# A change to a kernel

A Trainium2 kernel in raw Bass. Each change is traced through the code before it is run; then its result is given, and at the end why.

## The inputs

From the reference program:

~~~python
D_MODEL = 1024
BATCH = 1
SEQ = 256
DEPTH = 2
N_META = 16
CONV_GROUPS = 8
CONV_GROUP_DIM = 64
D_CONV = CONV_GROUPS * CONV_GROUP_DIM
CONV_WIDTH = 3
MLA_HEADS = 8
QK_NOPE = 64
QK_ROPE = 32
V_HEAD = 64
Q_LORA = 256
KV_LORA = 128
D_MLA = MLA_HEADS * V_HEAD
ROPE_BASE = 10000.0
Q_BLOCK = 128
NEG_INF = -1e30
D_FF = 2816
N_BRANCH = 2
ALPHA = (2 * DEPTH) ** 0.25
BETA = (8 * DEPTH) ** -0.25
LN_EPS = 1e-5
RMS_EPS = 1e-6
IN_SPLITS = (D_CONV, D_CONV, D_CONV, Q_LORA, KV_LORA, QK_ROPE, D_MODEL, D_MODEL)
D_IN = sum(IN_SPLITS)
CHUNK = 64
N_BRANCH_2 = 3
POOL_GROUPS = 4
POOL_GW = 128
POOL_W = POOL_GROUPS * POOL_GW
POOL_WINDOWS = (2, 4, 8, 16)
ML_HEADS = 4
ML_DH = 128
ML_W = ML_HEADS * ML_DH
CONV_W = 4
FOX_HEADS = 8
FOX_DH = 64
FOX_W = FOX_HEADS * FOX_DH
N_EXPERTS = 8
TOP_K = 2
D_FF_EXPERT = 3584
MOE_BLOCK = 128
NORM_EPS = 1e-6
IN_SIZES = (POOL_W, ML_W, ML_W, ML_W, ML_W, ML_HEADS, ML_HEADS, FOX_W, FOX_W, FOX_W, FOX_HEADS, N_BRANCH_2 * D_MODEL)
def setup_inputs(seed=0):
    out = dict(first_inputs(seed))
    for name, value in second_inputs(seed + 1).items():
        if name != "x":
            out[name + "_2"] = value
    return out
def setup_inputs(seed=0):
    import zlib
    import numpy as np
    out = dict(_drawn_inputs(seed))
    spreads = {}
    factors = {'mix_b_gate': 8.0,
     'q_norm_g': 8.0,
     'kv_norm_g': 6.786,
     'ml_b_i_2': 64.0,
     'moe_b_router_2': 3.671}
    for name, (base, spread) in spreads.items():
        noise = np.random.default_rng([zlib.crc32(name.encode()), seed]).standard_normal(out[name].shape)
        drawn = base * np.exp(spread * noise) if base else spread * noise
        out[name] = __import__('jax').numpy.asarray(drawn.astype(out[name].dtype))
    for name, factor in factors.items():
        out[name] = (out[name] * factor).astype(out[name].dtype)
    return out
~~~

## The kernel

This version passes the check below. Parts that the changes do not touch are left out, as marked.

~~~python
from contextlib import ExitStack
import numpy as np
import concourse.bass as bass
from concourse import mybir
F32 = mybir.dt.float32
F16 = mybir.dt.float16
BF16 = mybir.dt.bfloat16
U32 = mybir.dt.uint32
I32 = mybir.dt.int32
ALU = mybir.AluOpType
ACT = mybir.ActivationFunctionType
AX = mybir.AxisListType
P = 128
# ... lines 14 to 16 left out
META = 16
T1 = SEQ + META
T2 = SEQ
# ... lines 20 to 24 left out
EXPERTS = 8
# ... lines 26 to 33 left out
WS = 64.0
UNW = 1.0 / WS
# ... lines 36 to 44 left out
E_AHEAD = 3
# ... lines 46 to 49 left out
DOWN_UNITS = EC // 2
E_UNITS = UP_UNITS + DOWN_UNITS
assert E_UNITS % E_SLOTS == 0
# ... lines 53 to 58 stand in the diff
def schedule(rows, first, vec, act, gates, behind):
    out = {}
    sizes = [size for _, units, size, _, _, _ in rows for _ in range(units)] + behind
    at = 0
    for name, units, size, who, outputs, up in rows:
        out[name] = Phase(first + at, units, size, vec if who == "vec" else act, sizes[at + units:at + units + 2], gates)
# ... lines 65 to 67 left out
        gates += outputs if up else 0
    return out, first + at, vec, act, gates
# ... lines 70 to 127 left out
REST_OUT = {8: 0, 9: 1, "mean0": 2, 10: 3, "mean1": 4, 11: 5, 12: 6, 13: 7}
# ... lines 129 to 159 left out
def halves(banks):
    return banks.rearrange("p b (h t) -> p (b h) t", t=T2)
# ... lines 162 to 168 left out
def allocate(nc, ctx):
    k = Core()
    def sb(name, shape, dt):
        return ctx.enter_context(nc.sbuf_tensor(name, shape, dt))
    def sem(name):
        return ctx.enter_context(nc.semaphore(name))
# ... lines 175 to 178 left out
    k.x_hi = sb("x_hi", [P, KC, T1], F16)
    k.x_lo = sb("x_lo", [P, KC, T1], F16)
# ... lines 181 to 187 left out
    k.a_lo3 = ff[:, EC * P // 2:EC * P].bitcast(F16).rearrange("p (c t) -> p c t", t=P)
# ... lines 189 to 200 left out
    k.xt_hi = mix[:, 0:D].bitcast(F16).rearrange("p (b n) -> p b n", n=D)
    k.xt_lo = mix[:, D:2 * D].bitcast(F16).rearrange("p (b n) -> p b n", n=D)
    k.to_slot = mix[:, 2 * D:3 * D].bitcast(F16).rearrange("p (b e s) -> p b e s", b=2, s=P)
    at = 3 * D + (EXPERTS + 1) * T2 // 2
    k.to_token = mix[:, 3 * D:at].bitcast(F16).rearrange("p (e t) -> p e t", t=T2)
    k.d_hi = mix[:, at:at + D // 2].bitcast(F16)
    k.d_lo = mix[:, at + D // 2:at + D].bitcast(F16)
    at += D
    k.final_g = mix[:, at:at + D]
    k.zeros = mix[:, at + D:at + D + 256].bitcast(F16)
# ... lines 211 to 214 left out
    more16 = [ff[:, free + j * UNIT // 2:free + (j + 1) * UNIT // 2].bitcast(F16) for j in range(3)]
    more16.append(mix[:, at:at + UNIT // 2].bitcast(F16))
# ... lines 217 to 226 left out
    k.y_hi = sb("y_hi", [P, 3, 4, T1], F16)
    k.y_lo = sb("y_lo", [P, 3, 4, T1], F16)
    pa = sb("pa", [P, 4 * (T1 + 2)], F32)
    pb = sb("pb", [P, 4 * (T1 + 2)], F32)
    k.pa = pa[:, :].rearrange("p (c t) -> p c t", t=T1 + 2)
# ... lines 232 to 238 stand in the diff
    at += BUFS * T1
    k.pt = ff[:, at:at + 2 * 432].rearrange("p (b t) -> p b t", t=432)
    at = 16 * T2
# ... lines 242 to 263 left out
    k.rt = sb("rt", [P, 2, 8], F32)
    k.ga = sb("ga", [P, 2, EXPERTS], F32)
    k.gb = sb("gb", [P, 2, EXPERTS], F32)
# ... lines 267 to 272 stand in the diff
    k.more = sb("more", [P, 1], I32)
    k.slots = sb("slots", [P, P], F32)
    k.slot_col = sb("slot_col", [P, 1], F32)
# ... lines 276 to 281 left out
    k.ident = sb("ident", [P, P], F32)
# ... lines 283 to 286 left out
    k.ones = sb("ones", [P, P], F32)
# ... lines 288 to 298 left out
    k.eps = sb("eps", [P, 3], F32)
    k.warm = sb("warm", [P, 1], F32)
    k.ps = ctx.enter_context(nc.psum_tensor("ps", [P, 8, 512], F32))
# ... lines 302 to 388 left out
    k.xt_turned = sem("xt_turned")
    k.xt_hi_ready = sem("xt_hi_ready")
    k.xt_ready = sem("xt_ready")
    k.member_ready = sem("member_ready")
# ... lines 393 to 398 stand in the diff
    k.hi_gathered = sem("hi_gathered")
    k.lo_gathered = sem("lo_gathered")
    k.xe_hi_ready = sem("xe_hi_ready")
    k.xe_ready = sem("xe_ready")
    k.down_hi_ready = sem("down_hi_ready")
    k.down_ready = sem("down_ready")
    k.sum_added_to = sem("sum_added_to")
    k.all_added = sem("all_added")
    k.final_g_loaded = sem("final_g_loaded")
    k.final_std = sem("final_std")
# ... lines 409 to 415 stand in the diff
    k.cols2_ready = sem("cols2_ready")
    k.pe_steps = sem("pe_steps")
    k.sp_steps = sem("sp_steps")
# ... lines 419 to 535 left out
def act_program(act, k, i, out):
    def split(g, q, size):
# ... lines 538 to 544 left out
        act.activation(k.w_hi[:, s, 0:size], k.w32[:, s, 0:size], ACT.Copy, scale=WS).then_inc(k.hi_ready, 1)
    def unit_used(g, q):
        act.wait_ge(k.unit_done, q * SLOTS + (g + 1 + SLOTS))
    def up(phase, q, vec0, gates0, t, behind_norm=True, b0=None):
        def take_at(base):
            def take(trip, j, g, q):
# ... lines 551 to 553 left out
                act.activation(k.silu[:, j % 2, t], k.ps[:, 2 * (j % 2), t], ACT.Silu, scale=UNW).then_inc(k.silu_ready, 1)
# ... lines 555 to 602 left out
    def layer_norm(n, b0, q, following, last=False):
# ... lines 604 to 607 left out
        act.activation(k.std[:, 0, t], k.tmp[:, 1, t], ACT.Sqrt, bias=k.eps[:, 0:1]).then_inc(k.ln_std, 1)
        split(following + 2, q, UNIT)
        if last:
            for c in range(KC):
                act.wait_ge(k.ln_scaled, n * KC + (c + 1))
                act.activation(k.sq2[:, c, :], k.sq[:, c, META:T1], ACT.Square, bias=k.col[:, b0 + c:b0 + c + 1]).then_inc(k.rms_squared, 1)
# ... lines 614 to 621 left out
    def rms_square(c):
        act.activation(k.sq[:, c, 0:T2], k.h[:, c, META:T1], ACT.Square).then_inc(k.rms_squared, 1)
# ... lines 624 to 641 left out
    def rms_norm(n, following):
        act.wait_ge(k.rms_mean, n + 1)
        act.activation(k.tmp[:, 0, 0:T2], k.ps[:, 5, 0:T2], ACT.Sqrt, bias=k.eps[:, 1:2]).then_inc(k.rms_std, 1)
        if following is not None:
            if n:
                split(following.first + 2, 0, UNIT)
            for c in range(KC):
                act.wait_ge(k.rms_scaled, n * KC + c + 1)
                act.activation(k.x_hi[:, c, 0:T2], k.sq[:, c, 0:T2], ACT.Copy).then_inc(k.x_hi_ready, 1)
    def merge(phase, q, done0, t):
        def take(m):
# ... lines 653 to 656 left out
            act.activation(k.merged[:, m % 2, t], k.prod[:, m % 2, t], ACT.Copy, scale=0.5 * UNW).then_inc(k.merged_hi, 1)
# ... lines 658 to 663 left out
    def softmax_exp(b, queries, keys, pr=k.pr, sc=k.sc):
        act.activation(pr[0:queries, b, 0:keys], sc[0:queries, b, 0:keys], ACT.Exp, bias=k.stat[0:queries, b, 0:1],
                       accum_out=k.stat[0:queries, b, 1:2]).then_inc(k.exped, 1)
    def softmax_norm(b, queries, keys, pr=k.pr):
        act.activation(pr[0:queries, b, 0:keys], pr[0:queries, b, 0:keys], ACT.Copy, scale=k.stat[0:queries, b, 2:3]).then_inc(k.probs_ready, 1)
# ... lines 669 to 680 left out
    for l in range(DEPTH):
# ... lines 682 to 691 left out
        def take_vectors():
            act.wait_ge(k.vec_turned, l + 2)
            act.activation(k.gate_b[:, :], k.ps[:, 6, C1["gate_b"]:C1["gate_b"] + 16], ACT.Copy, scale=0.5)
            act.activation(k.col[:, :], k.ps[:, 6, 0:N1], ACT.Copy).then_inc(k.vec_ready, 1)
# ... lines 696 to 698 left out
        def take_columns(u, b):
            act.activation(k.mix1[:, 2 * u:2 * u + 2, :], k.ps[:, b:b + 2, 0:T1], ACT.Copy, scale=UNW).then_inc(k.act_evac, 1)
        win, mid, side = S1["win"], S1["mid"], S1["side"]
        for u in range(win.units):
# ... lines 703 to 710 left out
            if u == LAT_ROOT:
                act.wait_ge(k.lat_mean, l + 1)
                act.activation(k.std[:, 0, :], k.ps[:, 4, 0:T1], ACT.Sqrt, bias=k.eps[:, 1:2], scale=float(D) / 256)
                act.activation(k.std[:, 1, :], k.ps[:, 5, 0:T1], ACT.Sqrt, bias=k.eps[:, 1:2], scale=float(D) / 128).then_inc(k.lat_std, 1)
            if u == LAT_HI:
                act.wait_ge(k.lat_normed, l + 1)
                act.activation(k.y_hi[:, 2, 0:3, :], k.sq[:, 3:6, :], ACT.Copy).then_inc(k.lat_hi, 1)
# ... lines 718 to 725 left out
        for u in range(2):
            split(S1["uq"].first + u + AHEAD, q, (UNIT, S1["uk"].size)[u])
            for o in range(2):
                out_of(u, S1["uq"].first + u if o else None)
                h = 4 * u + 2 * o
                act.activation(k.qf[0:QK, h:h + 2, :], k.ps[0:QK, 2 * o:2 * o + 2, 0:T1], ACT.Copy, scale=UNW).then_inc(k.act_evac, 1)
# ... lines 732 to 735 left out
        for o in range(4):
            out_of(2 + o, S1["uk"].first if o == 3 else None)
            b = 2 * ((o + 1) % 2)
            act.activation(k.kf[0:NOPE, 2 * o:2 * o + 2, :], k.ps[0:NOPE, b:b + 2, 0:T1], ACT.Copy, scale=UNW).then_inc(k.act_evac, 1)
        split(side.first + 1, q, UNIT)
        for o in range(3):
            out_of(5 + o, S1["uv"].first if o == 2 else None)
            n = QB1[o][1]
            act.activation(k.vt1[0:n, o, :], k.ps[0:n, 2 * ((o + 1) % 2), :], ACT.Copy, scale=UNW).then_inc(k.act_evac, 1)
# ... lines 745 to 756 left out
        def copy_probs(h):
# ... lines 758 to 761 left out
            act.activation(k.pt[0:META, h % 2, 416:432], k.ps[0:META, 6 + h % 2, 416:432], ACT.Copy).then_inc(k.pt_ready, 1)
# ... lines 763 to 765 left out
        def pair_high(c):
            act.wait_ge(k.heads_summed, h0 + 2 * c + 2)
            act.activation(k.y_hi[:, 1, c, :], k.ps[:, 2 + c % 2, 0:T1], ACT.Copy).then_inc(k.y_hi_ready, 1)
# ... lines 769 to 806 left out
        last = l == DEPTH - 1
        down_norm(l * 3 + 2, S1["down2"], q, vec0, take_columns2 if last else None)
        layer_norm(l * 3 + 2, C1["ln_b"] + 2 * KC, q, L_UNITS, last)
    for l in range(DEPTH):
        s = S20 if l == 0 else S21
        rms_norm(2 * l, s["ml_qk"])
        def take_pairs(c0, turn=0):
            def take(trip, j, g, q):
                unit_used(g, q)
                b = 2 * ((j + turn) % 2)
                act.activation(k.mix2[:, c0 + 2 * j:c0 + 2 * j + 2, :], k.ps[:, b:b + 2, 0:T2], ACT.Copy, scale=UNW).then_inc(k.act_evac, 1)
# ... lines 818 to 823 left out
        def take_small(trip, j, g, q):
            unit_used(g, q)
            act.activation(k.gp[:, :, :], k.ps[:, 0:2, 0:16], ACT.Copy, scale=UNW).then_inc(k.act_evac, 1)
        over_units_ahead(act, s["small"], 0, split, take_small)
        def take_values(trip, j, g, q):
# ... lines 829 to 837 left out
            act.activation(k.vtok[:, :, 256 * j:256 * j + 256], k.ps[:, b:b + 2, 0:256], ACT.Copy, scale=UNW).then_inc(k.act_evac, 1)
# ... lines 839 to 841 left out
        act.activation(k.qkc[:, :, :], k.qkc[:, :, :], ACT.Silu).then_inc(k.qk_ready, 1)
# ... lines 843 to 850 left out
        def take_gated(u):
            unit_used(unit_of(u), 0)
            bank = 2 + (u if u < gated.units else REST_OUT[u]) % 2
            act.activation(k.mix2[:, 20 + 2 * u:22 + 2 * u, :], k.ps[:, bank, :].rearrange("p (c t) -> p c t", t=T2),
                           ACT.Tanh, scale=0.5 * UNW).then_inc(k.act_evac, 1)
# ... lines 856 to 864 left out
        def take_ml(pair):
            act.wait_ge(k.heads_summed, h0 + 6 + 2 * pair)
            sums = halves(k.ps[:, pair:pair + 1, :])
            act.activation(k.sq[:, 2 * pair:2 * pair + 2, 0:T2], sums, ACT.Square)
            act.activation(k.mix2[:, 4 + 2 * pair:6 + 2 * pair, :], sums, ACT.Copy).then_inc(k.ml_squared, 1)
        def take_mean(pair):
            act.wait_ge(k.ml_mean, 2 * l + pair + 1)
            bank = 2 + REST_OUT["mean%d" % pair] % 2
            act.activation(k.sq[:, 4 + 2 * pair:6 + 2 * pair, 0:T2], halves(k.ps[:, bank:bank + 1, :]),
                           ACT.Sqrt, bias=k.eps[:, 2:3], scale=4.0 * float(D) / P).then_inc(k.act_evac, 1)
        def fox_high(c):
            act.wait_ge(k.heads_summed, h0 + 2 * c + 2 + 4 * (c // 2))
            act.activation(k.y_hi[:, 2, c, 0:T2], k.ps[:, c % 2, 0:T2], ACT.Copy).then_inc(k.fox_hi, 1)
        def copy_probs(h):
# ... lines 879 to 881 left out
            act.activation(k.pt2[:, h % 2, :], k.ps[:, 6 + h % 2, 0:384], ACT.Copy).then_inc(k.pt_ready, 1)
# ... lines 883 to 929 left out
        act.activation(k.y_hi[:, 1, :, 0:T2], k.sq[:, 0:4, 0:T2], ACT.Copy).then_inc(k.ml_hi, 1)
# ... lines 931 to 937 left out
        if l == 0:
            up(s["up"], 0, 0, s["up"].gates, ALL2)
            down_squares(s["down"])
    act.dma_start(k.final_g, i["final_norm_g_2"].rearrange("(a n) -> a n", a=1).broadcast_to([P, D])).then_inc(k.final_g_loaded, 16)
    def expert_split(u, q):
        s = u % E_SLOTS
        act.wait_ge(k.e_loaded[s], q * (16 * E_UNITS // E_SLOTS) + (16 * (u // E_SLOTS) + 16))
        act.wait_ge(k.unit_done, q * E_UNITS + (E_FIRST + SLOTS + u + 1 - E_SLOTS))
        act.activation(k.e_hi[s], k.e_w32[s], ACT.Copy, scale=WS).then_inc(k.hi_ready, 1)
    act.activation(k.warm[:, :], k.eps[:, 0:1], ACT.Exp)
    act.wait_ge(k.unit_done, E_FIRST + SLOTS)
    for u in range(E_AHEAD):
# ... lines 950 to 960 stand in the diff
            b = u // 4 % 2
            if u < UP_UNITS and u % 4 == 1:
                act.wait_ge(k.unit_done, q * E_UNITS + (E_FIRST + SLOTS + u + 1))
# ... lines 964 to 969 stand in the diff
            if u == E_UNITS - 1:
                act.wait_ge(k.unit_done, q * E_UNITS + (E_FIRST + SLOTS + E_UNITS))
                act.wait_ge(k.sum_added_to, e + (r * (EXPERTS + 1) + 1))
                act.activation(k.d_hi, k.ps[:, 2:4, :].rearrange("p b n -> p (b n)"), ACT.Copy, scale=k.gate_now[:, 0:1]).then_inc(k.down_hi_ready, 1)
        expert_units(lambda u: expert_split(u, q), take, last)
    def moe_round(r):
# ... lines 976 to 983 stand in the diff
    moe_round(0)
    act.wait_ge(k.more_ready, 1)
# ... lines 986 to 990 left out
    for b in range(2):
        act.activation(k.squares[:, b, :], y[:, b, :], ACT.Square, accum_out=k.ms[:, b, 0:1])
    act.drain()
    act.activation(k.ms[:, :, 1], k.ms[:, :, 0], ACT.Sqrt, bias=k.eps[:, 1:2], scale=1.0 / D).then_inc(k.final_std, 1)
# ... lines 995 to 998 left out
def vec_program(vec, k, i, out):
    def split(g, q, size):
        s = g % SLOTS
        vec.wait_ge(k.hi_ready, q * SLOTS + (g + 1))
        vec.scalar_tensor_tensor(k.w_lo[:, s, 0:size], k.w32[:, s, 0:size], WS, k.w_hi[:, s, 0:size],
                                 ALU.mult, ALU.subtract).then_inc(k.parts_ready, 1)
# ... lines 1005 to 1008 left out
    def up(phase, q, gates0, t, factor):
        def take(trip, j, g, q):
            o, b = trip * SLOTS + j, j % 2
            vec.wait_ge(k.silu_ready, gates0 + o + (phase.gates + 1))
            vec.wait_ge(k.ff_ready, gates0 + o + (phase.gates + 1))
            vec.scalar_tensor_tensor(k.prod[:, b, t], k.silu[:, b, t], factor * UNW, k.ps[:, 2 * b + 1, t],
# ... lines 1015 to 1026 left out
    def center(n):
# ... lines 1028 to 1030 left out
        for c in range(EARLY):
            vec.tensor_tensor(k.h[:, c, t], k.h[:, c, t], shift, ALU.subtract).then_inc(k.ln_centered, 1)
# ... lines 1033 to 1054 left out
        over_units_ahead(vec, phase, q, split, take, loop=False)
# ... lines 1056 to 1082 left out
    def add_plain(m, acc):
        x = k.h[:, bass.ds(m, 1), META:T1]
        vec.scalar_tensor_tensor(x, acc[:, 0:T2].unsqueeze(1), UNW, x, ALU.mult, ALU.add).then_inc(k.vec_evac, 1)
# ... lines 1086 to 1091 left out
    def layer_norm(n, g0, b0, last=False):
# ... lines 1093 to 1098 left out
        vec.tensor_tensor(k.tmp[:, 1, cols], k.ps[:, 5, cols], k.tmp[:, 1, cols], ALU.subtract).then_inc(k.ln_spread, 1)
# ... lines 1100 to 1132 left out
    def softmax_max(b, queries, keys, sc=k.sc):
        vec.drain()
        vec.tensor_reduce(k.stat[0:queries, b, 0:1], sc[0:queries, b, 0:keys], AX.X, ALU.max, negate=True).then_inc(k.masked, 1)
# ... lines 1136 to 1146 left out
    vec.memset(k.eps[:, 2:3], 4.0 * RMS_EPS).then_inc(k.consts_set, 1)
# ... lines 1148 to 1158 left out
    for l in range(DEPTH):
# ... lines 1160 to 1166 left out
        def towards_latents(trip, j, g, q):
            u = trip * SLOTS + j
            if u == LAT_NORMED:
# ... lines 1170 to 1180 left out
                vec.tensor_tensor(k.kf[r, :, :], k.tmp[r, 0:1, :].broadcast_to([ROPE, HEADS1, T1]),
                                  k.tmp[r, 1:2, :].broadcast_to([ROPE, HEADS1, T1]), ALU.add).then_inc(k.k_full, 1)
            if u == LAT_LO:
                vec.wait_ge(k.lat_hi, l + 1)
                vec.tensor_tensor(k.y_lo[:, 2, 0:3, :], k.sq[:, 3:6, :], k.y_hi[:, 2, 0:3, :], ALU.subtract).then_inc(k.lat_ready, 1)
# ... lines 1186 to 1192 left out
        for n in range(2):
            vec.drain()
            vec.wait_ge(k.q_turned, l * 2 + n + 1)
            vec.tensor_tensor(k.sq[r, 0:4, :], k.ps[r, 4:8, 0:T1], k.sin[r, :].unsqueeze(1).broadcast_to([ROPE, 4, T1]), ALU.mult).then_inc(k.q_rot_used, 1)
# ... lines 1197 to 1206 left out
        def pair_low(c):
            vec.wait_ge(k.y_hi_ready, l * 4 + c + 1)
            vec.tensor_tensor(k.y_lo[:, 1, c, :], k.ps[:, 2 + c % 2, 0:T1], k.y_hi[:, 1, c, :], ALU.subtract).then_inc(k.y_ready, 1)
# ... lines 1210 to 1246 left out
    for l in range(DEPTH):
# ... lines 1248 to 1252 left out
        if l == 0:
            vec.tensor_scalar(k.pscale[:, :, :], k.col2[:, :, C2["pool_s"]:C2["pool_s"] + 4], UNW, None, ALU.mult).then_inc(k.consts_set, 1)
# ... lines 1255 to 1269 left out
        vec.tensor_tensor(k.gx[:, :, :], k.gp[:, :, :], k.gbias[:, l, :].unsqueeze(1).broadcast_to([P, 2, 16]), ALU.add).then_inc(k.small_ready, 1)
# ... lines 1271 to 1273 left out
        def beside_values(trip, j, g, q):
            conv(4 + j)
            if j == 1:
                vec.wait_ge(k.gate_ln, l + 1)
                vec.scalar_tensor_tensor(k.lf[:, :, :], k.gx[:, :, 4:16], 0.0, k.ge[:, :, 4:16], ALU.min, ALU.subtract).then_inc(k.lf_ready, 1)
# ... lines 1279 to 1293 left out
        vec.tensor_tensor(low, k.bias_rest, mid, ALU.subtract).then_inc(k.rows_ready, 1)
# ... lines 1295 to 1302 left out
        def ml_norm(bank, b, queries, keys):
            pr = k.pr2[:, b, 0:keys]
            vec.scalar_tensor_tensor(pr, k.ps[:, 4 + bank, 0:keys], float(P) ** -0.5, pr, ALU.mult, ALU.mult,
                                     accum_out=k.stat[:, b, 3:4]).then_inc(k.ml_weighed, 1)
# ... lines 1307 to 1329 left out
        def fox_low(c):
            vec.wait_ge(k.fox_hi, l * 4 + c + 1)
            vec.tensor_tensor(k.y_lo[:, 2, c, 0:T2], k.ps[:, c % 2, 0:T2], k.y_hi[:, 2, c, 0:T2],
                              ALU.subtract).then_inc(k.fox_parts, 1)
# ... lines 1334 to 1338 left out
        for n, (kind, h, j) in enumerate(ITEMS2):
# ... lines 1340 to 1357 left out
            if n == GROUP_AT[1] + 5:
# ... lines 1359 to 1361 left out
                vec.tensor_tensor(k.y_lo[:, 0, :, 0:T2], k.pa[:, :, 0:T2], k.y_hi[:, 0, :, 0:T2], ALU.subtract).then_inc(k.group_parts, 1)
# ... lines 1363 to 1376 left out
        vec.tensor_tensor(k.y_lo[:, 1, :, 0:T2], k.sq[:, 0:4, 0:T2], k.y_hi[:, 1, :, 0:T2], ALU.subtract).then_inc(k.ml_parts, 1)
# ... lines 1378 to 1397 left out
        def add_chunks(u):
            unit_used(g + u, 0)
            x, b = k.h[:, 2 * u:2 * u + 2, META:T1], 2 * (u % 2)
            vec.scalar_tensor_tensor(x, k.ps[:, b:b + 2, 0:T2], UNW, x, ALU.mult, ALU.add).then_inc(k.vec_evac, 1)
# ... lines 1402 to 1407 left out
        else:
            vec.memset(k.to_token[:, 0, :], 0.0)
# ... lines 1410 to 1413 left out
        x = k.h[:, 6:8, META:T1]
        vec.wait_ge(k.wo_half, DEPTH + l + 1)
        vec.scalar_tensor_tensor(x[:, 0, :], k.ps[:, 2, 0:T2], UNW, x[:, 0, :], ALU.mult, ALU.add).then_inc(k.wo_half_out, 1)
# ... lines 1417 to 1419 left out
        vec.scalar_tensor_tensor(x[:, 1, :], k.ps[:, 3, 0:T2], UNW, x[:, 1, :], ALU.mult, ALU.add).then_inc(k.vec_evac, 1)
# ... lines 1421 to 1425 left out
    def expert_split(u, q):
        s = u % E_SLOTS
        vec.wait_ge(k.hi_ready, q * E_UNITS + (E_FIRST + u + 1))
        vec.scalar_tensor_tensor(k.e_lo[s], k.e_w32[s], WS, k.e_hi[s], ALU.mult, ALU.subtract).then_inc(k.parts_ready, 1)
    expert_split(0, 0)
    vec.wait_ge(k.routed, 1)
    vec.tensor_tensor(k.lg[:, :, :], k.ps[:, 6:8, 0:EXPERTS],
                      k.rb[:, :].unsqueeze(1).broadcast_to([P, 2, EXPERTS]), ALU.add)
# ... lines 1434 to 1439 left out
    vec.tensor_tensor(k.rt[:, :, 0], k.top[:, :, 1], k.top[:, :, 0], ALU.subtract).then_inc(k.lg_ready, 1)
    vec.drain()
    vec.tensor_copy(k.topf[:, :, :], k.topi[:, :, :])
    vec.drain()
    for b in range(2):
        for n, dst in enumerate((k.ga, k.gb)):
# ... lines 1446 to 1451 stand in the diff
    vec.reciprocal(k.rt[:, :, 3], k.rt[:, :, 2])
    vec.drain()
    vec.tensor_tensor(k.rt[:, :, 4], k.rt[:, :, 1], k.rt[:, :, 3], ALU.mult)
    vec.drain()
# ... lines 1456 to 1495 stand in the diff
            if u < UP_UNITS and u % 4 == 3:
                vec.wait_ge(k.unit_done, q * E_UNITS + (E_FIRST + SLOTS + u + 1))
                vec.wait_ge(k.silu_ready, q * BLOCKS + (E_GATES + u // 4 + 1))
                vec.wait_ge(k.ff_ready, q * BLOCKS + (E_GATES + u // 4 + 1))
                vec.scalar_tensor_tensor(k.e_prod[:, b, :], k.e_silu[:, b, :], UNW, k.ps[:, 2 * b + 1, :],
# ... lines 1501 to 1506 stand in the diff
                                         ALU.mult, ALU.subtract).then_inc(k.down_ready, 1)
        expert_units(lambda u: expert_split(u, q), take, last)
    def moe_round(r):
        if r:
            vec.wait_ge(k.sum_added_to, r * (EXPERTS + 1))
            vec.memset(k.d_hi, 0.0)
# ... lines 1513 to 1523 stand in the diff
    with vec.If(more > 0):
        moe_round(1)
# ... lines 1526 to 1532 left out
def pool_program(pool, k, i, out):
    def up(phase, vec0, t, a_hi, a_lo, beside=None):
        def take(trip, j, g, q):
# ... lines 1536 to 1540 left out
            pool.tensor_tensor(a_lo[:, bass.ds(o, 1), t], k.prod[:, b:b + 1, t], a_hi[:, bass.ds(o, 1), t], ALU.subtract).then_inc(k.ff_ready, 1)
# ... lines 1542 to 1575 left out
    def merge(done0, t):
        for m in range(KC):
            pool.wait_ge(k.merged_hi, done0 + m + 1)
            pool.tensor_tensor(k.x_lo[:, m, t], k.merged[:, m % 2, t], k.x_hi[:, m, t], ALU.subtract).then_inc(k.merged_ready, 1)
# ... lines 1580 to 1603 left out
    for c in range(KC):
        pool.wait_ge(k.x_hi_ready, c + 1)
        pool.tensor_tensor(k.x_lo[:, c, :], k.h[:, c, :], k.x_hi[:, c, :], ALU.subtract).then_inc(k.x_ready, 1)
# ... lines 1607 to 1609 left out
    for l in range(DEPTH):
# ... lines 1611 to 1627 left out
        pool.tensor_copy(k.y_hi[:, 0, :, :], c_acc)
        pool.drain()
        pool.tensor_tensor(k.y_lo[:, 0, :, :], c_acc, k.y_hi[:, 0, :, :], ALU.subtract).then_inc(k.conv_ready, 1)
# ... lines 1631 to 1634 left out
    for l in range(DEPTH):
# ... lines 1636 to 1653 left out
        for n in range(4):
            src = (k.pb, k.pa)[n % 2]
            pool.tensor_tensor(src[:, n, z:z + T2], src[:, n, z:z + T2], k.mix2[:, n, :], ALU.subtract)
        pool.drain()
        for n in range(4):
            src = (k.pb, k.pa)[n % 2]
            pool.tensor_copy(k.y_hi[:, 0, n, 0:T2], src[:, n, z:z + T2])
        pool.drain()
        for n in range(4):
            src = (k.pb, k.pa)[n % 2]
            a = pool.tensor_tensor(k.y_lo[:, 0, n, 0:T2], src[:, n, z:z + T2], k.y_hi[:, 0, n, 0:T2], ALU.subtract)
        a.then_inc(k.pool_ready, 1)
        merge((DEPTH + l) * KC, ALL2)
        add_rms(2 * l + 1, 6)
# ... lines 1668 to 1673 stand in the diff
            prod = k.e_prod[:, b, :].rearrange("p (c s) -> p c s", s=P)
            pool.wait_ge(k.vec_evac, q * BLOCKS + (E_VEC + 2 + block + 1))
            pool.sem_inc(k.pool_steps, 1)
            pool.tensor_copy(k.a_hi3[:, rows, :], prod)
            pool.drain()
            pool.tensor_tensor(k.a_lo3[:, rows, :], prod, k.a_hi3[:, rows, :], ALU.subtract).then_inc(k.ff_ready, 1)
    def moe_round(r):
        with pool.Fori(0, EXPERTS) as e:
            expert(e + r * EXPERTS)
# ... lines 1683 to 1687 left out
def pe_program(pe, k, i, out):
    def parts(acc, w_hi, w_lo, x_hi, x_lo, first, last):
        pe.matmul(acc, w_hi, x_hi, start=first, stop=False)
        pe.matmul(acc, w_hi, x_lo, start=False, stop=False)
        return pe.matmul(acc, w_lo, x_hi, start=False, stop=last)
    def chain(acc, s, tiles, x_hi, x_lo, first=True, last=True):
# ... lines 1694 to 1704 left out
    def opening(phase, q, evac, evac0, x_hi, x_lo, t, chunk, n_step, kc_step, late=False, both=TOGETHER):
# ... lines 1706 to 1757 left out
    def up(phase, q, vec0, x_hi, x_lo, t, chunk, late=False):
# ... lines 1759 to 1768 left out
    def down(phase, q, vec0, gates, a_hi, a_lo, t, fc, behind=None):
        half = fc // 2
        def unit(trip, j, g, q):
            second = j % 2
            weights(g, q)
            pe.wait_ge(k.ff_ready, gates + (2 + (1 + second) * half))
# ... lines 1775 to 1781 left out
    def wide(phase, q, evac, evac0, x_hi, x_lo, t, chunk=None, behind=None, late=False, turn=0):
        before = 0
# ... lines 1784 to 1796 left out
    def add_mean(n, x, first=False, last=False):
        return pe.matmul(k.ps[:, 4, kept(n)], k.mean_w[:, :], x[:, kept(n)], start=first, stop=last)
    def add_var(n, x, first=False, last=False):
# ... lines 1800 to 1850 left out
    def rms_sum(x, first=False, last=False):
# ... lines 1852 to 1882 left out
    for l in range(DEPTH):
# ... lines 1884 to 1887 left out
        pe.transpose(k.ps[:, 6, 0:N1], k.rows[:, :], k.ident[0:N1, 0:N1]).then_inc(k.vec_turned, 1)
# ... lines 1889 to 1901 left out
        x_hi, x_lo = k.y_hi[:, 2], k.y_lo[:, 2]
# ... lines 1903 to 1939 left out
        for b, (first, n, _) in enumerate(QB1):
# ... lines 1941 to 2027 left out
    x_hi, x_lo = k.x_hi[:, :, 0:T2], k.x_lo[:, :, 0:T2]
    for l in range(DEPTH):
# ... lines 2030 to 2065 left out
        def gated_half(u, half):
            early = u < gated.units
            g = gated.first + u if early else rest.first + u - gated.units
            bank = 2 + (u if early else REST_OUT[u]) % 2
# ... lines 2070 to 2183 left out
        def branch2(trip, j, g, q):
# ... lines 2185 to 2187 left out
            for n in range(3):
# ... lines 2189 to 2194 left out
                a = chain(k.ps[:, b + n // 2, 256 * (n % 2):256 * (n % 2) + 256], st, [(n * 512 + c * P, P, c) for c in range(4)],
                          k.y_hi[:, n, :, 0:T2], k.y_lo[:, n, :, 0:T2])
# ... lines 2197 to 2199 left out
        if l == 0:
            up(s["up"], 0, 0, x_hi, x_lo, ALL2, normed((3 * DEPTH + 2 * l + 1) * KC))
            down(s["down"], 0, 0, s["up"].gates, k.a_hi2, k.a_lo2, ALL2, FC)
    for c in range(KC):
        pe.wait_ge(k.rms_scaled, (2 * DEPTH - 1) * KC + c + 1)
        for t in range(2):
            a = pe.matmul(k.ps[:, 6 + t, 0:EXPERTS], k.sq[:, c, t * P:(t + 1) * P], k.wr[:, c, :], start=c == 0, stop=c == KC - 1)
    a.then_inc(k.routed, 1)
# ... lines 2208 to 2238 stand in the diff
        pe.wait_ge(k.down_ready, added)
        stand_alone()
        for t in range(2):
            for x in (k.d_hi, k.d_lo):
                for n in range(2):
                    a = pe.matmul(y[:, t * D + n * BLOCK:t * D + (n + 1) * BLOCK],
# ... lines 2245 to 2251 stand in the diff
        pe.wait_ge(k.xe_ready, q + 1)
        stand_alone()
        def expert_weights(u):
            pe.wait_ge(k.parts_ready, q * E_UNITS + (E_FIRST + SLOTS + u + 1))
        for u in range(UP_UNITS):
            s, block, second = u % E_SLOTS, u // 4, u % 2
            bank = 2 * (block % 2) + u // 2 % 2
# ... lines 2259 to 2261 left out
            for c in range(BLOCK_CHUNKS):
                for kc in range(half):
                    w = slice(kc * BLOCK + c * P, kc * BLOCK + (c + 1) * P)
                    a = parts(k.ps[:, bank, c * P:(c + 1) * P], k.e_hi[s][:, w], k.e_lo[s][:, w],
# ... lines 2266 to 2273 stand in the diff
            expert_weights(u)
            if d == 0:
                pe.wait_ge(k.vec_evac, q * BLOCKS + (E_VEC + 2 + BLOCKS - 1))
# ... lines 2277 to 2286 left out
            if u == HI_GATHERED and not last:
                pe.wait_ge(k.vec_evac, q * BLOCKS + (E_VEC + 2 + BLOCKS))
                stand_alone()
                gather(k.xt_hi, e + 1).then_inc(k.hi_gathered, 1)
            if u == LO_GATHERED and not last:
                pe.wait_ge(k.xe_hi_ready, q + 2)
                stand_alone()
                gather(k.xt_lo, e + 1).then_inc(k.lo_gathered, 1)
    def gather_first(r):
        gather(k.xt_hi, 0).then_inc(k.hi_gathered, 1)
# ... lines 2297 to 2316 stand in the diff
        expert(r, EXPERTS - 1, last=True)
        add_expert(r * (EXPERTS + 1) + EXPERTS + 1, EXPERTS)
    moe_round(0)
# ... lines 2320 to 2383 left out
~~~

## The check

Each version is built for the chip and then run in the instruction-level simulator with its race detector on. The run must end, and the outputs must be finite and agree with the reference within bounds. A version can fail by a data race, a semaphore race, a deadlock, NaN or inf, wrong values, a read of memory that it has not written, or a refusal by the build. The simulator fills memory that was never written with NaN and refuses most reads of bytes that still belong to an earlier tile.

## Change 1, to the kernel above

~~~diff
--- before.py
+++ after.py
@@ -53,6 +53,8 @@
 HI_GATHERED, HI_TAKEN, LO_GATHERED, LO_TAKEN = UP_UNITS + 2, UP_UNITS + 3, UP_UNITS + 6, UP_UNITS + 7
 SUM_ADDED = 1
 SPREAD = (4, 0)
+RANKS_SPREAD, RANKS_TAKEN, GATES_SUMMED, GATES_TAKEN, SUM_BEGUN = 1, 3, 9, 11, 15
+GATE_SCALE = 2.0 ** 14
 class Phase:
     def __init__(self, first, units, size, base, after, gates):
         self.first, self.units, self.size, self.base, self.after, self.gates = first, units, size, base, after, gates
@@ -232,7 +234,6 @@
     k.pb = pb[:, :].rearrange("p (c t) -> p c t", t=T1 + 2)
     k.e_silu = pa[:, 0:2 * BLOCK].rearrange("p (b n) -> p b n", n=BLOCK)
     k.e_prod = pb[:, 0:2 * BLOCK].rearrange("p (b n) -> p b n", n=BLOCK)
-    k.scratch = k.y_hi[:, :, :, :].rearrange("p a c t -> p (a c t)")[:, 0:EXPERTS * T2].rearrange("p (e t) -> p e t", t=T2)
     at = 2 * n
     k.sc = k.sq[:, 4:4 + BUFS, :]
     k.pr = ff[:, at:at + BUFS * T1].rearrange("p (b t) -> p b t", t=T1)
@@ -267,6 +268,9 @@
     k.gates = sb("gates", [P, 2, EXPERTS], F32)
     k.member = sb("member", [P, 2, EXPERTS], F32)
     k.sel = sb("sel", [P, 2, EXPERTS], F32)
+    k.sel16 = sb("sel16", [P, 2, EXPERTS], F16)
+    k.gates16 = sb("gates16", [P, 2, EXPERTS, 2], F16)
+    k.ident16 = sb("ident16", [P, P], F16)
     k.slot_gate = sb("slot_gate", [P, EXPERTS], F32)
     k.gate_now = sb("gate_now", [P, 1], F32)
     k.most = sb("most", [P, 1], F32)
@@ -393,6 +397,11 @@
     k.rank_summed = sem("rank_summed")
     k.sel_ready = sem("sel_ready")
     k.sel_spread = sem("sel_spread")
+    k.first_marked = sem("first_marked")
+    k.slots_marked = sem("slots_marked")
+    k.gates_split = sem("gates_split")
+    k.gates_summed = sem("gates_summed")
+    k.ident16_made = sem("ident16_made")
     k.choice_ready = sem("choice_ready")
     k.more_ready = sem("more_ready")
     k.slots_ready = sem("slots_ready")
@@ -409,7 +418,6 @@
     k.row_ready = sem("row_ready")
     k.lg_ready = sem("lg_ready")
     k.lg_exped = sem("lg_exped")
-    k.gate_spread = sem("gate_spread")
     k.stored = sem("stored")
     k.rows2_loaded = sem("rows2_loaded")
     k.cols2_turned = sem("cols2_turned")
@@ -950,11 +958,15 @@
         expert_split(u, 0)
     act.wait_ge(k.lg_ready, 1)
     act.activation(k.rt[:, :, 1], k.rt[:, :, 0], ACT.Exp).then_inc(k.lg_exped, 1)
-    act.wait_ge(k.xt_turned, 1)
-    act.activation(k.xt_hi[:, :, :], k.ps[:, 0:4, :].rearrange("p (b c) n -> p b (c n)", b=2), ACT.Copy).then_inc(k.xt_hi_ready, 1)
-    def take_gathered(n):
+    act.activation(k.warm[:, :], k.eps[:, 0:1], ACT.Silu)
+    for t in range(2):
+        act.wait_ge(k.xt_turned, t + 1)
+        act.activation(k.xt_hi[:, t, :], k.ps[:, 2 * t:2 * t + 2, :].rearrange("p b n -> p (b n)"), ACT.Copy).then_inc(k.xt_hi_ready, 1)
+    def gathered(bank):
+        return k.ps[:, bank:bank + 2, :].rearrange("p b (c s) -> p (b c) s", s=P)
+    def take_gathered(n, bank=0):
         act.wait_ge(k.hi_gathered, n + 1)
-        act.activation(k.x_hi[:, :, 0:P], k.ps[:, 0:2, :].rearrange("p b (c s) -> p (b c) s", s=P), ACT.Copy).then_inc(k.xe_hi_ready, 1)
+        act.activation(k.x_hi[:, :, 0:P], gathered(bank), ACT.Copy).then_inc(k.xe_hi_ready, 1)
     def expert(r, e, last):
         q = e + r * EXPERTS
         def take(u):
@@ -964,6 +976,7 @@
                 act.wait_ge(k.vec_evac, q * BLOCKS + (E_VEC + 2 + u // 4 - 1))
                 act.activation(k.e_silu[:, b, :], k.ps[:, 2 * b, :], ACT.Silu, scale=UNW).then_inc(k.silu_ready, 1)
             if u == UP_UNITS:
+                act.wait_ge(k.slots_ready, r + 1)
                 act.activation(k.gate_now[:, :], k.slot_gate[:, bass.ds(e, 1)], ACT.Copy)
             if u == HI_TAKEN and not last:
                 take_gathered(q + 1)
@@ -976,8 +989,12 @@
         if r:
             for u in range(E_AHEAD):
                 expert_split(u, r * EXPERTS)
-        take_gathered(r * EXPERTS)
-        act.wait_ge(k.slots_ready, r + 1)
+        if r:
+            take_gathered(r * EXPERTS)
+        else:
+            take_gathered(0, SPREAD[0])
+            act.wait_ge(k.lo_gathered, 1)
+            act.activation(k.x_lo[:, :, 0:P], gathered(SPREAD[0] + 2), ACT.Copy).then_inc(k.xe_ready, 1)
         with act.Fori(0, EXPERTS - 1) as e:
             expert(r, e, last=False)
         expert(r, EXPERTS - 1, last=True)
@@ -1446,6 +1463,16 @@
             vec.tensor_scalar(dst[:, b, :], k.eidx[:, :], k.topf[:, b, n:n + 1], None, ALU.is_equal)
     vec.drain()
     vec.tensor_tensor(k.member[:, :, :], k.ga[:, :, :], k.gb[:, :, :], ALU.add).then_inc(k.member_ready, 1)
+    vec.wait_ge(k.rank_summed, 1)
+    ranks = k.ps[:, 5, 0:2 * EXPERTS].rearrange("p (b e) -> p b e", e=EXPERTS)
+    vec.tensor_tensor(k.sel[:, :, :], k.member[:, :, :], ranks, ALU.mult)
+    vec.tensor_tensor(k.sel16[:, :, :], k.member[:, :, :], ranks, ALU.mult).then_inc(k.sel_ready, 1)
+    vec.drain()
+    def mark(e, r):
+        for b in range(2):
+            a = vec.tensor_scalar(k.to_slot[:, b, e, :], k.slots[:, :], float(P * r), k.sel[:, b, e:e + 1], ALU.add, ALU.is_equal)
+        return a
+    mark(0, 0).then_inc(k.first_marked, 1)
     vec.wait_ge(k.lg_exped, 1)
     vec.tensor_scalar(k.rt[:, :, 2], k.rt[:, :, 1], 1.0, None, ALU.add)
     vec.drain()
@@ -1456,40 +1483,35 @@
     for b in range(2):
         vec.tensor_scalar(k.ga[:, b, :], k.ga[:, b, :], k.rt[:, b, 3:4], None, ALU.mult)
     vec.drain()
-    for b in range(2):
-        vec.scalar_tensor_tensor(k.gates[:, b, :], k.gb[:, b, :], k.rt[:, b, 4:5], k.ga[:, b, :], ALU.mult, ALU.add)
-    vec.wait_ge(k.rank_summed, 1)
-    vec.tensor_tensor(k.sel[:, :, :], k.member[:, :, :], k.ps[:, 5, 0:2 * EXPERTS].rearrange("p (b e) -> p b e", e=EXPERTS), ALU.mult).then_inc(k.sel_ready, 1)
-    def dispatch(r):
-        first = SPREAD[r]
-        spread = halves(k.ps[:, first:first + 4, :])
+    for t in range(2):
+        if t == 1:
+            for b in range(2):
+                vec.scalar_tensor_tensor(k.gates[:, b, :], k.gb[:, b, :], k.rt[:, b, 4:5], k.ga[:, b, :], ALU.mult, ALU.add)
+        vec.wait_ge(k.xt_hi_ready, t + 1)
+        a = vec.tensor_tensor(k.xt_lo[:, t, :], k.ps[:, 2 * t:2 * t + 2, :].rearrange("p b n -> p (b n)"), k.xt_hi[:, t, :], ALU.subtract)
+    a.then_inc(k.xt_ready, 1)
+    vec.tensor_scalar(k.gates16[:, :, :, 0], k.gates[:, :, :], GATE_SCALE, None, ALU.mult)
+    vec.drain()
+    vec.scalar_tensor_tensor(k.gates16[:, :, :, 1], k.gates[:, :, :], GATE_SCALE, k.gates16[:, :, :, 0], ALU.mult, ALU.subtract).then_inc(k.gates_split, 1)
+    def take_ranks(r):
+        vec.wait_ge(k.sel_spread, r + 1)
+        vec.tensor_scalar(k.to_token[:, 1:1 + EXPERTS, :], halves(k.ps[:, SPREAD[r]:SPREAD[r] + 4, :]), -float(P * r), k.slot_col[:, 0:1],
+                          ALU.add, ALU.is_equal).then_inc(k.choice_ready, 1)
+    def take_gates(r):
+        sums = k.ps[:, SPREAD[r], :]
+        vec.wait_ge(k.gates_summed, r + 1)
+        vec.tensor_reduce(k.slot_gate[:, :], sums[:, 0:2 * EXPERTS].rearrange("p (e n) -> p e n", n=2), AX.X, ALU.add)
+        if r == 0:
+            vec.tensor_reduce(k.most[:, :], sums[:, 2 * EXPERTS:3 * EXPERTS], AX.X, ALU.max)
         vec.drain()
-        for b in range(2):
-            for e in range(EXPERTS):
-                vec.tensor_scalar(k.to_slot[:, b, e, :], k.slots[:, :], float(P * r), k.sel[:, b, e:e + 1], ALU.add, ALU.is_equal)
         if r == 0:
-            vec.wait_ge(k.xt_hi_ready, 1)
-            vec.tensor_tensor(k.xt_lo[:, :, :], k.ps[:, 0:4, :].rearrange("p (b c) n -> p b (c n)", b=2), k.xt_hi[:, :, :], ALU.subtract).then_inc(k.xt_ready, 1)
-        vec.wait_ge(k.sel_spread, r + 1)
-        if r == 0:
-            vec.tensor_reduce(k.most[:, :], spread, AX.XY, ALU.max)
-        vec.tensor_scalar(k.to_token[:, 1:1 + EXPERTS, :], spread, -float(P * r), k.slot_col[:, 0:1], ALU.add, ALU.is_equal).then_inc(k.choice_ready, 1)
-        if r == 0:
-            vec.drain()
             vec.tensor_scalar(k.more[:, :], k.most[:, :], float(P), None, ALU.is_gt).then_inc(k.more_ready, 1)
-            take_gathered(r * EXPERTS)
-            expert_split(1, 0)
-        vec.wait_ge(k.gate_spread, r + 1)
-        for e in range(EXPERTS):
-            a = vec.scalar_tensor_tensor(k.scratch[:, e, :], k.to_token[:, 1 + e, :], UNW, spread[:, e, :],
-                                         ALU.mult, ALU.mult, accum_out=k.slot_gate[:, e:e + 1])
-        a.then_inc(k.slots_ready, 1)
-        if r == 1:
-            take_gathered(r * EXPERTS)
+        vec.tensor_scalar(k.slot_gate[:, :], k.slot_gate[:, :], UNW / GATE_SCALE, None, ALU.mult).then_inc(k.slots_ready, 1)
+        vec.drain()
     def take_gathered(n):
         vec.wait_ge(k.lo_gathered, n + 1)
         vec.tensor_copy(k.x_lo[:, :, 0:P], k.ps[:, 0:2, :].rearrange("p b (c s) -> p (b c) s", s=P)).then_inc(k.xe_ready, 1)
-    def expert(r, e, last):
+    def expert(r, e, last, first=False):
         q = e + r * EXPERTS
         def take(u):
             b = u // 4 % 2
@@ -1501,6 +1523,10 @@
                                          ALU.mult, ALU.mult).then_inc(k.vec_evac, 1)
             if u == LO_TAKEN and not last:
                 take_gathered(q + 1)
+            if first and u == RANKS_TAKEN:
+                take_ranks(0)
+            if first and u == GATES_TAKEN:
+                take_gates(0)
             if u == E_UNITS - 1:
                 vec.wait_ge(k.down_hi_ready, q + 1)
                 vec.scalar_tensor_tensor(k.d_lo, k.ps[:, 2:4, :].rearrange("p b n -> p (b n)"), k.slot_gate[:, bass.ds(e, 1)], k.d_hi,
@@ -1513,11 +1539,19 @@
             vec.memset(k.d_lo, 0.0).then_inc(k.down_ready, 1)
             for u in range(E_AHEAD):
                 expert_split(u, r * EXPERTS)
-        dispatch(r)
-        if not r:
-            expert_split(E_AHEAD - 1, 0)
-        with vec.Fori(0, EXPERTS - 1) as e:
-            expert(r, e, last=False)
+            for e in range(EXPERTS):
+                mark(e, r)
+            take_ranks(r)
+            take_gates(r)
+            take_gathered(r * EXPERTS)
+            with vec.Fori(0, EXPERTS - 1) as e:
+                expert(r, e, last=False)
+        else:
+            for u in range(1, E_AHEAD):
+                expert_split(u, 0)
+            expert(0, 0, last=False, first=True)
+            with vec.Fori(1, EXPERTS - 1) as e:
+                expert(0, e, last=False)
         expert(r, EXPERTS - 1, last=True)
     moe_round(0)
     more = vec.value_load(k.more[0:1, 0:1], min_val=0, max_val=1)
@@ -1668,6 +1702,12 @@
         if l == 0:
             up(s["up"], 0, ALL2, k.a_hi2, k.a_lo2)
             add_rms(2, 7)
+    pool.tensor_copy(k.ident16[:, :], k.ident[:, :]).then_inc(k.ident16_made, 1)
+    pool.wait_ge(k.sel_ready, 1)
+    for e in range(1, EXPERTS):
+        for b in range(2):
+            a = pool.tensor_scalar(k.to_slot[:, b, e, :], k.slots[:, :], k.sel[:, b, e:e + 1], None, ALU.is_equal)
+    a.then_inc(k.slots_marked, 1)
     def expert(q):
         for block in range(BLOCKS):
             b, rows = block % 2, slice(block * BLOCK_CHUNKS, (block + 1) * BLOCK_CHUNKS)
@@ -2208,31 +2248,40 @@
     for t in range(2):
         for c in range(KC):
             a = pe.transpose(k.ps[:, 2 * t + c // 4, (c % 4) * P:(c % 4 + 1) * P], k.sq[:, c, t * P:(t + 1) * P], k.ident[:, :])
-    a.then_inc(k.xt_turned, 1)
+        a.then_inc(k.xt_turned, 1)
     pe.wait_ge(k.member_ready, 1)
     pe.matmul(k.ps[:, 5, 0:EXPERTS], k.tri[:, :], k.member[:, 0, :], start=True, stop=True)
     pe.matmul(k.ps[:, 5, EXPERTS:2 * EXPERTS], k.ones[:, :], k.member[:, 0, :], start=True, stop=False)
     pe.matmul(k.ps[:, 5, EXPERTS:2 * EXPERTS], k.tri[:, :], k.member[:, 1, :], start=False, stop=True).then_inc(k.rank_summed, 1)
-    pe.wait_ge(k.sel_ready, 1)
     def start_experts_sum():
         pe.wait_ge(k.zeros_set, 1)
         for b in range(4):
             pe.matmul(k.ps[:, 4 + b, :], k.zeros[:, 0:P], k.zeros, start=True, stop=False)
         for t in range(2):
             for c in range(KC):
-                pe.matmul(k.ps[:, 4 + 2 * t + c // 4, (c % 4) * P:(c % 4 + 1) * P], k.h[:, c, META + t * P:META + (t + 1) * P], k.ident[:, :],
-                          start=False, stop=False)
-    def spread_columns(x, first):
+                a = pe.matmul(k.ps[:, 4 + 2 * t + c // 4, (c % 4) * P:(c % 4 + 1) * P], k.h[:, c, META + t * P:META + (t + 1) * P], k.ident[:, :],
+                              start=False, stop=False)
+        return a
+    def spread_ranks(r):
         for e in range(EXPERTS):
             for t in range(2):
-                a = pe.matmul(k.ps[:, first + e // 2, (e % 2) * T2 + t * P:(e % 2) * T2 + (t + 1) * P],
-                              x[:, t, e:e + 1].broadcast_to([P, P]), k.ident[:, :], start=True, stop=True)
-        return a
+                a = pe.matmul(k.ps[:, SPREAD[r] + e // 2, (e % 2) * T2 + t * P:(e % 2) * T2 + (t + 1) * P],
+                              k.sel16[:, t, e:e + 1].broadcast_to([P, P]), k.ident16[:, :], start=True, stop=True)
+        a.then_inc(k.sel_spread, 1)
+    def sum_gates(r):
+        pe.wait_ge(k.choice_ready, r + 1)
+        for e in range(EXPERTS):
+            for t in range(2):
+                a = pe.matmul(k.ps[:, SPREAD[r], 2 * e:2 * e + 2], k.to_slot[:, t, e, :], k.gates16[:, t, e, :], start=t == 0, stop=t == 1)
+        if r == 0:
+            for t in range(2):
+                a = pe.matmul(k.ps[:, SPREAD[r], 2 * EXPERTS:3 * EXPERTS], k.ones[:, :], k.member[:, t, :], start=t == 0, stop=t == 1)
+        a.then_inc(k.gates_summed, 1)
     y = k.ps[:, 4:8, :].rearrange("p b n -> p (b n)")
-    def gather(x, e):
+    def gather(x, e, bank=0):
         for c in range(KC):
             for t in range(2):
-                a = pe.matmul(k.ps[:, c // 4, (c % 4) * P:(c % 4 + 1) * P], x[:, t, c * P:(c + 1) * P],
+                a = pe.matmul(k.ps[:, bank + c // 4, (c % 4) * P:(c % 4 + 1) * P], x[:, t, c * P:(c + 1) * P],
                               k.to_slot[:, t, bass.ds(e, 1), :], start=t == 0, stop=t == 1)
         return a
     def add_expert(added, e):
@@ -2245,7 +2294,7 @@
                                   k.to_token[:, bass.ds(e, 1), t * P:(t + 1) * P].rearrange("p a t -> p (a t)"),
                                   x[:, n * BLOCK:(n + 1) * BLOCK], start=False, stop=False)
         a.then_inc(k.sum_added_to, 1)
-    def expert(r, e, last):
+    def expert(r, e, last, first=False):
         q = e + r * EXPERTS
         added = e + (r * (EXPERTS + 1) + 1)
         half = KC // 2
@@ -2266,8 +2315,18 @@
                               k.x_hi[:, second * half + kc, 0:P], k.x_lo[:, second * half + kc, 0:P],
                               second == 0 and c == 0 and kc == 0, second == 1 and c == BLOCK_CHUNKS - 1 and kc == half - 1)
             a.then_inc(k.unit_done, 1)
-            if u == SUM_ADDED:
+            if u == SUM_ADDED and not first:
                 add_expert(added, e)
+            if first and u == RANKS_SPREAD:
+                pe.wait_ge(k.ident16_made, 1)
+                spread_ranks(0)
+            if first and u == GATES_SUMMED:
+                pe.wait_ge(k.gates_split, 1)
+                pe.wait_ge(k.slots_marked, 1)
+                sum_gates(0)
+            if first and u == SUM_BEGUN:
+                pe.wait_ge(k.slots_ready, 1)
+                start_experts_sum().then_inc(k.sum_added_to, 1)
         for d in range(DOWN_UNITS):
             u = UP_UNITS + d
             s = u % E_SLOTS
@@ -2297,20 +2356,20 @@
         pe.wait_ge(k.xe_hi_ready, r * EXPERTS + 1)
         gather(k.xt_lo, 0).then_inc(k.lo_gathered, 1)
     def moe_round(r):
-        spread_columns(k.sel, SPREAD[r]).then_inc(k.sel_spread, 1)
         if r == 0:
+            pe.wait_ge(k.first_marked, 1)
+            pe.wait_ge(k.xt_hi_ready, 2)
+            gather(k.xt_hi, 0, SPREAD[0]).then_inc(k.hi_gathered, 1)
             pe.wait_ge(k.xt_ready, 1)
-            gather_first(r)
-        pe.wait_ge(k.choice_ready, r + 1)
-        spread_columns(k.gates, SPREAD[r]).then_inc(k.gate_spread, 1)
-        pe.wait_ge(k.slots_ready, r + 1)
-        if r == 0:
-            start_experts_sum()
+            gather(k.xt_lo, 0, SPREAD[0] + 2).then_inc(k.lo_gathered, 1)
         else:
+            spread_ranks(r)
+            sum_gates(r)
+            pe.wait_ge(k.slots_ready, r + 1)
             gather_first(r)
         if r == 0:
             for e in range(EXPERTS - 1):
-                expert(r, e, last=False)
+                expert(r, e, last=False, first=e == 0)
         else:
             with pe.Fori(0, EXPERTS - 1) as e:
                 expert(r, e, last=False)
~~~

### Trace

1. Hunks in order.
- Constants: RANKS_SPREAD=1, RANKS_TAKEN=3, GATES_SUMMED=9, GATES_TAKEN=11, SUM_BEGUN=15, GATE_SCALE=16384.
- `allocate`: `scratch` is dropped; `sel16`, `gates16` and `ident16` are added (fp16, 32 + 64 + 256 bytes per partition); five semaphores are added and `gate_spread` is removed.
- ScalarE: `xt_hi` is copied in two halves; the first gather is read from banks 4-5 and 6-7, and ScalarE writes the first `x_lo`; the `slots_ready` wait moves to UP_UNITS.
- VectorE: `sel`, `sel16` and `mark(0, 0)` come early; `gates` is written inside the `xt_lo` loop; `gates16`, `take_ranks` and `take_gates` are new; expert 0 is peeled.
- Pool: `ident16` and `to_slot` for experts 1 to 7.
- PE: `xt_turned` per half, `spread_ranks`, `sum_gates`, a late `start_experts_sum`, and no `add_expert` in the first expert.

2. Transposed x. PE fills banks 0-1 and gives `xt_turned`=1, then banks 2-3 and gives 2. ScalarE reads banks 2t and 2t+1 after `xt_turned >= t+1`. VectorE reads the same banks after `xt_hi_ready >= t+1`, so no bank has two engines at once. Expert 0's up units rewrite banks 0-3; PE has passed `pe.wait_ge(k.xt_ready, 1)`, whose increment sits on VectorE's last read.

3. First gather. Bank 5 held the ranks, read twice by VectorE. PE waits `first_marked`, which follows those reads and a drain, before writing banks 4-5. Banks 6-7 held the router logits; `member_ready` depends on their read. ScalarE copies 4-5 into `x_hi`, waits `lo_gathered` 1, copies 6-7 into `x_lo` and gives `xe_ready`=1. PE enters expert 0 at `xe_ready >= 1`.

4. Can `xe_ready` be met by the wrong engine's increment? VectorE's increment to 2 needs `lo_gathered` 2. PE gives that only after `xe_hi_ready >= 2`, and ScalarE gives the latter after its own `xe_ready` increment. The two are ordered.

5. The removed `pe.wait_ge(k.sel_ready, 1)`. `spread_ranks(0)` reads `sel16` after u=1. PE has by then waited `first_marked`, which VectorE gives after writing `sel16` and draining. `ident16_made` covers `ident16`. Banks 4-7 are free, since `xe_ready` 1 follows ScalarE's reads. Ranks of at most 256 are exact in fp16.

6. Unit points in expert 0. VectorE at u=3 waits `sel_spread` 1, reads banks 4-7, writes `to_token[1:9]` and gives `choice_ready` 1. PE after u=9 waits `gates_split`, `slots_marked` and `choice_ready`, then writes bank 4. VectorE at u=11 waits `gates_summed` 1. PE after u=15 waits `slots_ready` 1, then starts the sum in banks 4-7. Each wait looks to earlier work, with splits already about three units ahead, so no cycle shows. How `expert_units` interleaves is left out.

7. Accumulation in bank 4. For each e, t=0 starts and t=1 ends before the next start. A later start clears bits but not data, as the Trainium skill's PSUM page says, and finished columns are never added to again. Columns 0-15 hold gate halves and 16-23 hold counts; both `tensor_reduce` shapes, [P,8,2] to [P,8] and [P,8] to [P,1], fit. A gate of at most 1 times 16384 fits fp16, and high plus low keeps about 22 bits. The maximum count equals the maximum inclusive rank that the old reduce took.

8. Skipped `add_expert` in expert 0. The sum start gives `sum_added_to`=1, the value that the skipped call gave. Expert 1 has added=2 and waits `down_ready` 2: the initial increment plus expert 0's. ScalarE's `d_hi` write waits `sum_added_to` 1, which lies after VectorE's `slots_ready`, so the setup on VectorE is earlier. The total stays 9 for round 1.

9. Pool. `pool.wait_ge(k.sel_ready, 1)` precedes its reads of `sel`, whose write is the VectorE instruction just before the one that increments; VectorE is FIFO. Pool writes experts 1-7 and VectorE writes expert 0, so the bytes are disjoint. PE's gather for e=1 comes after `slots_marked`. All operands are SBUF.

10. Round 1. VectorE waits `sum_added_to` 9, marks all slots, then takes ranks from banks 0-3. PE's `sum_gates(1)` waits `choice_ready` 2, after the marks. `gather_first` waits `slots_ready` 2 before overwriting bank 0. ScalarE waits `slots_ready` 2 at UP_UNITS. Nothing is open here.

11. VectorE neighbours of the new instructions. `sel16` then `drain` then `mark` is closed. `slot_gate` and `most` are written, drained and then read; closed. The first `gates16` write is drained before the second instruction reads it.

12. `gates`. Inside the loop at t=1 stand `vec.scalar_tensor_tensor(k.gates[:, b, :], ...)`, `vec.wait_ge(k.xt_hi_ready, 2)`, and the `xt_lo` subtract. Next comes `vec.tensor_scalar(k.gates16[:, :, :, 0], k.gates[:, :, :], GATE_SCALE, ...)`. Is there a drain between writer and reader? None is printed; the last one stands before the t loop. Does the semaphore wait order it? `xt_hi_ready` 2 comes from ScalarE, which depends on `xt_turned` and its own queue, with nothing behind the `gates` write. `xt_ready` is incremented but VectorE never waits on it there. The old reader of `gates` was PE, ordered through `sel_ready`; the VectorE reader is new.

13. Does the `xt_lo` subtract between them close it? The Trainium skill's VectorE page says the automatic pipeline flush does not make a same-engine read-after-write safe, though it measured that one intervening instruction removed the stale read. On the chip, 1024 elements of `xt_lo` would therefore likely hide it. A race detector asks for an ordering edge, and there is none. The code before the change treated the same shape strictly: `most` was reduced, the long `to_token` instruction followed, and a `vec.drain()` still stood before `most` was read. The ScalarE `gate_now` write and its distant read are tied by the chain `hi_ready`, `parts_ready`, `unit_done`; `gates` has no such chain. The suspicion stays open.

14. Weighing. Semaphore counts, banks, shapes and number ranges hold on the printed lines. The one fault found is the read of `gates` by `gates16` with neither drain nor semaphore after the writes, in straight-line code met on every schedule before the experts start. Values would probably still be right, so the expected failure is a reported data race. The doubt is whether the detector accepts an intervening VectorE instruction as order.

Verdict before the run: it fails with a data race (chance of passing: 38 in 100).

### Result

The version failed with a data race.

~~~text
RaceCondition: Single-core race (core 0)
READ(gates) without proper synchronization with prior op WRITE(gates) which is DVE instruction #1478, but this READ is only synchronized with DVE instructions through #1476.
Prior Instruction I-8568 : DVE TensorScalarPtr out=[dt.float32@gates_set:[[16, 128], [1, 8]]] in=[dt.float32@gb_set:[[16, 128], [1, 8]], dt.float32@rt_set+4:[[16, 128], [1, 1]], dt.float32@ga_set:[[16, 128], [1, 8]]] op0=AluOpType.mult reverse0=False op1=AluOpType.add reverse1=False apply_transpose=False is_tensor_scalar_addr=False is_scalar_tensor_tensor=True is_tensor_tensor_scan=False negate_second_output=False 
Current Instruction I-8572 : DVE TensorScalarPtr out=[dt.float16@gates16_set:[[32, 128], [2, 16]]] in=[dt.float32@gates_set:[[16, 128], [1, 16]], 16384] op0=AluOpType.mult reverse0=False op1=AluOpType.bypass reverse1=False apply_transpose=False is_tensor_scalar_addr=False is_scalar_tensor_tensor=False is_tensor_tensor_scan=False negate_second_output=False 
~~~

## Trying a fix

Steps 12 to 14 found it: I-8568 is the `gates` write for the last `b`, DVE #1478; I-8572 is the first `gates16` instruction, synchronized only through #1476. A `vec.drain()` after the `t` loop supplies the order. The other printed VectorE pairs are already drained.

~~~diff
--- before.py
+++ after.py
@@ -1491,4 +1491,5 @@
         a = vec.tensor_tensor(k.xt_lo[:, t, :], k.ps[:, 2 * t:2 * t + 2, :].rearrange("p b n -> p (b n)"), k.xt_hi[:, t, :], ALU.subtract)
     a.then_inc(k.xt_ready, 1)
+    vec.drain()
     vec.tensor_scalar(k.gates16[:, :, :, 0], k.gates[:, :, :], GATE_SCALE, None, ALU.mult)
     vec.drain()
~~~

The drain stands after both `gates` writes and before their first reader, so both are finished when `gates16` is computed; the second reader follows it too. It changes no semaphore count, bank or space. The remaining risk is a fault later in the order that the race hid, in the peeled expert, the shared `xe_ready` or the gate sums in bank 4. The printed counts and waits agree there, so a pass is likely. Chance of passing: 80 in 100.

The patched version passed the check.

The run confirms that one real `vec.drain()` cures the reported fault; the patched version was not run on a chip. It also orders `gates16` after the `xt_lo` subtract, and takes back nothing of the change. Two slips in the cause: "for the last `b`" is block 0, by the scalar `rt_set+4`; and not all are "already drained", since `member` is ordered through PE by `rank_summed`.

## Why change 1 failed

The deciding rule is the checker's, shown by the message: a same-engine read after a write needs a synchronising edge, and an instruction in between is none. Before the change, `sel_ready` followed the writes and PE waited for it. For the chip, the Trainium skill's VectorE page measured that one intervening instruction removed the stale read, so the `xt_lo` subtract points to a right result there. The failing version on a chip: not run.

The trace in hindsight. Steps 12 and 13 decided it: step 12 found the missing order, and step 13 kept the suspicion open despite the subtract in between.

Recounted: `sel16`, `gates16` and `ident16` take 32, 64 and 256 bytes per partition, and `sum_added_to` ends round 0 at 1 + 7 + 1 = 9.

The result settles step 14's doubt: the detector does not take an intervening VectorE instruction as order. The patched version keeps the rest of the change and passes, which agrees with the bank, semaphore and range arguments of steps 2 to 11. Step 6 left the unseen interleaving of `expert_units` open; the pass settles it for the simulator only.

To carry over. When an engine reads a tile that it wrote itself, as when the reader moves over from another engine, look between the write and the read for a drain, or for a semaphore wait on an increment that is ordered after the write. A wait on another engine's unrelated work, or an instruction in between, does not satisfy this race detector.
